# A change to a kernel

A Trainium2 kernel in Tile for eight cores. Each change is traced through the code before it is run; then its result is given, and at the end why.

## The inputs

From the reference program:

~~~python
D_MODEL = 2048
BATCH = 1
SEQ = 512
DEPTH = 1
HEAD_DIM = 64
N_Q_HEADS = 16
N_KV_HEADS = 2
Q_PER_KV = N_Q_HEADS // N_KV_HEADS
ATTN_WIDTH = N_Q_HEADS * HEAD_DIM
KV_WIDTH = N_KV_HEADS * HEAD_DIM
WINDOW = 128
BLOCK = 128
ROPE_THETA = 10000.0
CONV_WIDTH = D_MODEL - ATTN_WIDTH
CONV_GROUPS = CONV_WIDTH // HEAD_DIM
SHORT_CONV_K = 3
MIX_WIDTH = ATTN_WIDTH + CONV_WIDTH
IN_WIDTH = ATTN_WIDTH + 2 * KV_WIDTH + 3 * CONV_WIDTH
D_FF = 5632
FFN_CONV_K = 3
LN_EPS = 1e-5
DEEPNORM_ALPHA = (2 * DEPTH) ** 0.25
DEEPNORM_BETA = (8 * DEPTH) ** -0.25
NEG_INF = -1e30
kernel_name = "hymba_swa_sink_shortconv_convffn_deepnorm"
_drawn_inputs = setup_float32
def setup_float32(seed: int = 0) -> dict:
    key = jax.random.key(0)
    ks = jax.random.split(key, 12)
    f32 = jnp.float32
    x = jax.random.normal(ks[0], (BATCH, SEQ, D_MODEL), f32)
    w_in = jax.random.normal(ks[1], (DEPTH, D_MODEL, IN_WIDTH), f32) * D_MODEL ** -0.5
    attn_sinks = jax.random.normal(ks[2], (DEPTH, N_Q_HEADS), f32) * 0.5
    short_conv_w = jax.random.normal(ks[3], (DEPTH, SHORT_CONV_K, CONV_WIDTH), f32) * SHORT_CONV_K ** -0.5
    w_out = jax.random.normal(ks[4], (DEPTH, MIX_WIDTH, D_MODEL), f32) * (MIX_WIDTH ** -0.5 * DEEPNORM_BETA)
    ln1_g = 1.0 + 0.02 * jax.random.normal(ks[5], (DEPTH, D_MODEL), f32)
    ln1_b = 0.02 * jax.random.normal(ks[6], (DEPTH, D_MODEL), f32)
    ffn_w_up = jax.random.normal(ks[7], (DEPTH, D_MODEL, 2 * D_FF), f32) * D_MODEL ** -0.5
    ffn_conv_w = jax.random.normal(ks[8], (DEPTH, FFN_CONV_K, 2 * D_FF), f32) * FFN_CONV_K ** -0.5
    ffn_w_down = jax.random.normal(ks[9], (DEPTH, D_FF, D_MODEL), f32) * (D_FF ** -0.5 * DEEPNORM_BETA)
    ln2_g = 1.0 + 0.02 * jax.random.normal(ks[10], (DEPTH, D_MODEL), f32)
    ln2_b = 0.02 * jax.random.normal(ks[11], (DEPTH, D_MODEL), f32)
    return {"x": x, "w_in": w_in, "attn_sinks": attn_sinks, "short_conv_w": short_conv_w,
            "w_out": w_out, "ln1_g": ln1_g, "ln1_b": ln1_b, "ffn_w_up": ffn_w_up,
            "ffn_conv_w": ffn_conv_w, "ffn_w_down": ffn_w_down, "ln2_g": ln2_g, "ln2_b": ln2_b}
def setup_float32(seed=0):
    import zlib
    import numpy as np
    out = dict(_drawn_inputs(seed))
    spreads = {}
    factors = {'attn_sinks': 22.813, 'ln2_g': 8.208, 'ln2_b': 8.33}
    for name, (base, spread) in spreads.items():
        noise = np.random.default_rng([zlib.crc32(name.encode()), seed]).standard_normal(out[name].shape)
        drawn = base * np.exp(spread * noise) if base else spread * noise
        out[name] = __import__('jax').numpy.asarray(drawn.astype(out[name].dtype))
    for name, factor in factors.items():
        out[name] = (out[name] * factor).astype(out[name].dtype)
    return out
def setup_inputs():
    return {k: jnp.asarray(v).astype(jnp.bfloat16) for k, v in setup_float32(0).items()}
~~~

## The kernel

This version passes the check below.

~~~python
import numpy as np
import ml_dtypes
from concourse import bass, mybir
BF = mybir.dt.bfloat16
F32 = mybir.dt.float32
OP = mybir.AluOpType
AF = mybir.ActivationFunctionType
ALL = ("core_a", "core_b", "hbm")
ALPHA = 2.0 ** 0.25
EPS = 1e-5
NEG = -1e30
H = 256
def input_shard_spec():
    return {
        "w_out": (None, None, ALL),
        "ffn_w_down": (None, None, ALL),
        "short_conv_w": (None, None, ALL),
        "attn_sinks": (None, ALL),
    }
def _constants():
    mats = np.zeros((128, 4, 128), np.float32)
    mats[:, 0, :] = np.eye(128)
    for b in (0, 64):
        for i in range(32):
            mats[b + 32 + i, 1, b + i] = -1.0
            mats[b + i, 1, b + 32 + i] = 1.0
    for i in range(64):
        mats[i, 2, i] = 1.0
        mats[i, 2, 64 + i] = 1.0
    for b in (0, 64):
        for i in range(32):
            mats[32 + i, 3, b + i] = -1.0
            mats[i, 3, b + 32 + i] = 1.0
    inv = 10000.0 ** (-np.arange(32, dtype=np.float64) / 32)
    ang = np.arange(512, dtype=np.float64)[None, :] * inv[:, None]
    trig = np.stack([np.tile(np.cos(ang), (4, 1)), np.tile(np.sin(ang), (4, 1))], 1)
    return mats.astype(ml_dtypes.bfloat16), trig.astype(np.float32).astype(ml_dtypes.bfloat16)
def kernel(tc, ins, outs):
    nc = tc.nc
    PE, V, A, G, SP = nc.tensor, nc.vector, nc.scalar, nc.gpsimd, nc.sync
    x, w_in, w_up, w_dn = ins["x"], ins["w_in"], ins["ffn_w_up"], ins["ffn_w_down"]
    cw = ins["ffn_conv_w"]
    out = outs[0]
    mats_np, trig_np = _constants()
    mats_d = nc.inline_tensor(mats_np, name="c_mats")
    trig_d = nc.inline_tensor(trig_np, name="c_trig")
    from contextlib import ExitStack
    with ExitStack() as es:
        pp = es.enter_context(tc.sbuf_pool(name="pp", bufs=1))
        wp = es.enter_context(tc.sbuf_pool(name="wp", bufs=1))
        tp = es.enter_context(tc.sbuf_pool(name="tp", bufs=2))
        ps = es.enter_context(tc.psum_pool(name="ps", bufs=8))
        KB = 1024
        def bank(shape, dt, name):
            return ps.tile(shape, dt, tag="b", name=name)
        xin = wp.tile([128, 4, 2048], BF, name="xin", offset=0)
        xT = wp.tile([128, 16, 512], BF, name="xT", offset=16 * KB)
        wi = [wp.tile([128, 16, 128], BF, name=f"wi{i}", offset=(32 + 4 * i) * KB) for i in range(5)]
        HW = H + 2
        hR = [[wp.tile([128, 8, HW], BF, name=f"hR{h}{j}", offset=52 * KB + (2 * h + j) * 4160) for j in range(2)] for h in range(2)]
        mR = [pp.tile([128, 8 * 130], F32, name=f"mR{i}") for i in range(4)]
        mRv = [[mR[h * 2 + p][:].bitcast(BF)[:, 0 : 8 * H].rearrange("p (r f) -> p r f", r=8) for p in range(2)] for h in range(2)]
        oRf = [t[:].rearrange("p (r f) -> p r f", r=8) for t in mR]
        oRv = [t[:].bitcast(BF).rearrange("p (r f) -> p r f", r=8) for t in mR]
        aR = [[pp.tile([128, 8, H], BF, name=f"aR{h}{j}") for j in range(5)] for h in range(2)]
        aHt = pp.tile([128, 8, H], BF, name="aHt")
        aH = [aHt[64 * h : 64 * h + 64, :, :] for h in range(2)]
        aHc = [pp.tile([128, 4, H], BF, name=f"aHc{h}") for h in range(2)]
        sR = [pp.tile([128, 8, 4], F32, name=f"sR{h}") for h in range(2)]
        recv = [m for m in mR] + [t for r in hR for t in r] + [t for r in aR for t in r] + [aHt] + sR
        mats = pp.tile([128, 3, 128], BF, name="mats")
        identt = pp.tile([128, 128], BF, name="identt")
        trig = pp.tile([128, 2, 512], BF, name="trig")
        mask = pp.tile([128, 2, 256], BF, name="mask")
        wo = pp.tile([128, 16, 256], BF, name="wo")
        wuA = [pp.tile([128, 16, 256], BF, name=f"wuA{s}") for s in range(2)]
        KB0 = 9
        wuB0 = pp.tile([128, KB0, 960], BF, name="wuB0")
        xoT = pp.tile([128, 2, 512], BF, name="xoT")
        xoG = pp.tile([128, 2, 512], BF, name="xoG")
        vrows = pp.tile([64, 128], BF, name="vrows")
        vw = pp.tile([6, 2, 3, 128], BF, name="vw")
        vec = pp.tile([128, 72], F32, name="vec")
        gown = pp.tile([128, 4], F32, name="gown")
        sink = pp.tile([128, 2], F32, name="sink")
        sinkb = pp.tile([128, 2], BF, name="sinkb")
        kr = pp.tile([128, 640], BF, name="kr")
        vtok = pp.tile([128, 4, 64], BF, name="vtok")
        chs = pp.tile([128, 514], BF, name="chs")
        ones = pp.tile([128, 128], BF, name="ones")
        mhalf = pp.tile([128, 2], F32, name="mhalf")
        epst = pp.tile([128, 1], F32, name="epst")
        stc = pp.tile([128, 11, 2], F32, name="stc")
        pidv = V.partition_id()
        pida = A.partition_id()
        kvR = aHt
        kvs = pp.tile([128, 256], BF, name="kvs")
        pidp = PE.partition_id()
        ident = identt[:]
        es.enter_context(tc.manual_schedule(engines={mybir.EngineType.PE, mybir.EngineType.Pool, mybir.EngineType.SP, mybir.EngineType.DVE, mybir.EngineType.Activation}))
        def after(d, e):
            tc.add_manual_dep(d.ins, e.ins.name, mybir.DependencyInfo(mybir.DependencyClass.Sync, mybir.DependencyReason.DATA), reason="pace")
        paced = []
        def pace(o, i):
            d = SP.dma_start(out=o, in_=i)
            if len(paced) >= 2:
                after(d, paced[-2])
            paced.append(d)
            return d
        V.memset(ones[:], 1.0)
        V.memset(vrows[32:64, :], 0.0)
        V.memset(vw[:], 0.0)
        G.memset(identt[:], 1.0)
        G.affine_select(out=identt[:], in_=identt[:], pattern=[[1, 128]], compare_op=OP.is_equal, fill=0.0, base=0, channel_multiplier=-1)
        def load_x(h, f0, f1):
            SP.dma_start(out=xin[:, 2 * h : 2 * h + 2, f0:f1], in_=x[0, h * H : (h + 1) * H, f0:f1].rearrange("(b p) f -> p b f", p=128))
        def load_wi(i, cols, k0, k1, fn):
            o = 0
            for c0, n in cols:
                fn(wi[i][:, k0:k1, o : o + n], w_in[0, k0 * 128 : k1 * 128, bass.ds(c0, n)].rearrange("(k p) f -> p k f", p=128))
                o += n
        def plain(o, i):
            SP.dma_start(out=o, in_=i)
        load_x(0, 0, 512)
        load_x(0, 512, 1024)
        pid = SP.partition_id()
        def cw_rows(t):
            SP.dma_start(out=vw[0:5, :, t, :], in_=cw3[t, :, bass.ds(pid * 704, 640)].rearrange("s (c f) -> c s f", c=5))
        cw3 = cw[0, :, :].rearrange("t (s f) -> t s f", s=2)
        for c in range(4):
            if c > 1:
                load_x(0, c * 512, c * 512 + 512)
            load_wi(1, [(pid * 128, 128)], 4 * c, 4 * c + 4, plain)
        SP.dma_start(out=sinkb[:], in_=ins["attn_sinks"][0, :].partition_broadcast(128))
        load_wi(2, [(pid * 128 + 2304, 128)], 0, 8, plain)
        SP.dma_start(out=vrows[32:35, :], in_=ins["short_conv_w"][0, :, :])
        load_wi(2, [(pid * 128 + 2304, 128)], 8, 16, plain)
        cw_rows(0)
        load_x(1, 0, 1024)
        SP.dma_start(out=vrows[0:16, :], in_=ins["ln1_g"][0, :].rearrange("(k f) -> k f", f=128))
        load_x(1, 1024, 2048)
        SP.dma_start(out=vrows[16:32, :], in_=ins["ln1_b"][0, :].rearrange("(k f) -> k f", f=128))
        SP.dma_start(out=mats[:], in_=mats_d[:, 1:4, :])
        load_wi(0, [((pid // 4) * 64 + 1024, 64)], 0, 16, plain)
        cw_rows(1)
        SP.dma_start(out=wi[0][:, :, 64:128], in_=w_in[0, :, bass.ds((pid // 4) * 64 + 1152, 64)].rearrange("(k p) f -> p k f", p=128))
        cw_rows(2)
        SP.dma_start(out=trig[:], in_=trig_d[:, :, :])
        SP.dma_start(out=vw[5:6, 0, :, :].rearrange("p t (s f) -> p (t s) f", s=2), in_=cw3[:, :, bass.ds(pid * 704 + 640, 64)].rearrange("t s f -> (t s) f"))
        for i, c0 in ((3, 3328), (4, 1280)):
            load_wi(i, [(pid * 128 + c0, 128)], 0, 8, pace)
            load_wi(i, [(pid * 128 + c0, 128)], 8, 16, pace)
        for q in range(2):
            pace(wo[:, q * 8 : q * 8 + 8, :], ins["w_out"][0, q * 1024 : q * 1024 + 1024, :].rearrange("(k p) f -> p k f", p=128))
        for q in range(2):
            for s in range(2):
                pace(wuA[s][:, q * 8 : q * 8 + 8, :], w_up[0, q * 1024 : q * 1024 + 1024, bass.ds(pid * 704 + 5632 * s, 256)].rearrange("(k p) f -> p k f", p=128))
        def load_wuB(t, k0, ka, kb):
            for s in range(2):
                pace(t[:, ka - k0 : kb - k0, s * 512 : s * 512 + 448], w_up[0, ka * 128 : kb * 128, bass.ds(pid * 704 + 5632 * s + 256, 448)].rearrange("(k p) f -> p k f", p=128))
        V.memset(kvs[:, 192:256], 0.0)
        V.memset(epst[:], EPS)
        V.memset(mhalf[:], -0.5)
        V.memset(kr[:, 0:128], 0.0)
        V.memset(chs[:, 0:2], 0.0)
        G.memset(mask[:], 0.0)
        G.memset(mask[:, 0, 0:128], NEG)
        G.affine_select(out=mask[:], in_=mask[:], pattern=[[0, 2], [1, 256]], compare_op=OP.is_gt, fill=NEG, base=0, channel_multiplier=-1)
        G.affine_select(out=mask[:], in_=mask[:], pattern=[[0, 2], [-1, 256]], compare_op=OP.is_ge, fill=NEG, base=128, channel_multiplier=1)
        dmy = pp.tile([128, 2], F32, name="dmy")
        A.activation(dmy[:], mhalf[:], AF.Exp)
        nsem = 1 + 4 + 6 + 12 + 4
        cc = es.enter_context(tc.collective(replica_groups=[list(range(8))], shared_outs=[t[:] for t in recv], sems=nsem))
        sem_i = [0]
        def gather(dst, src, acq):
            s = cc.sems[sem_i[0]]
            sem_i[0] += 1
            inc = cc.remote_dma_broadcast_einops(dst, src, remote_sem=s, repeat="R p f -> S p R f")
            cc.wait_inc(s, 16, acquire=[acq])
        def copy_to(eng, o, i):
            if eng is A:
                A.activation(o, i, AF.Copy)
            else:
                V.tensor_copy(o, i)
        def trc(h, c):
            t = bank([128, 4, H], BF, f"xt{h}{c}")
            for kk in range(4):
                for b in range(2):
                    PE.transpose(t[:, kk, b * 128 : b * 128 + 128], xin[:, 2 * h + b, (4 * c + kk) * 128 : (4 * c + kk + 1) * 128], ident)
            copy_to((V, A)[c % 2], xT[:, 4 * c : 4 * c + 4, h * H : (h + 1) * H], t[:])
        def proj_part(t, i, h, k0, k1):
            for k in range(k0, k1):
                PE.matmul(t[:], wi[i][:, k, :], xT[:, k, h * H : (h + 1) * H], start=(k == 0), stop=(k == 15))
        def proj(i, h):
            t = bank([128, H], F32, f"pj{i}{h}")
            for k in range(16):
                PE.matmul(t[:], wi[i][:, k, :], xT[:, k, h * H : (h + 1) * H], start=(k == 0), stop=(k == 15))
            return t
        def cosv(h):
            return trig[:, 0, h * H : (h + 1) * H]
        def sinv(h):
            return trig[:, 1, h * H : (h + 1) * H]
        def kv_send():
            t = bank([128, 128], F32, "kvp")
            q4 = pidp % 4
            for k in range(16):
                PE.matmul(t[:], wi[0][:, k, :], xT[:, k, bass.ds(q4 * 128, 128)], start=(k == 0), stop=(k == 15))
            kvb = tp.tile([128, 128], BF, tag="kvb", bufs=1)
            A.activation(kvb[:], t[:], AF.Copy)
            return kvb
        def kv_send2(kvb):
            kd = bank([128, 2, 128], F32, "kd")
            PE.matmul(kd[:, 0, :], mats[:, 1, :], kvb[:], start=True, stop=True)
            PE.matmul(kd[:, 1, :], mats[:, 2, :], kvb[:], start=True, stop=True)
            vt = bank([128, 128], BF, "vt")
            PE.transpose(vt[:], kvb[:], ident)
            A.activation(kvs[:, 128:192], vt[:, 64:128], AF.Copy)
            v4 = pidv % 4
            t1 = tp.tile([128, 128], BF, tag="k1", bufs=1)
            t2 = tp.tile([128, 128], BF, tag="k2", bufs=1)
            V.tensor_tensor(t1[:], kd[:, 0, :], trig[:, 0, bass.ds(v4 * 128, 128)], op=OP.mult)
            V.tensor_tensor(t2[:], kd[:, 1, :], trig[:, 1, bass.ds(v4 * 128, 128)], op=OP.mult)
            V.tensor_tensor(kvs[:, 0:128], t1[:], t2[:], op=OP.add)
            gather(kvR[:], kvs[:], kvR[:])
        def kv_recv():
            V.tensor_copy(kr[:, 128:640].rearrange("p (a b) -> p a b", a=4), kvR[:, bass.ds((pidv // 4) * 4, 4), 0:128])
            A.activation(vtok[:], kvR[:, bass.ds((pida // 4) * 4, 4), 128:192], AF.Copy)
        def q_cast(h, t):
            qb = tp.tile([128, H], BF, tag="qb")
            A.activation(qb[:], t[:], AF.Copy, scale=0.125)
            return qb
        def q_post(h, qb):
            qd = bank([128, H], F32, f"qd{h}")
            PE.matmul(qd[:], mats[:, 0, :], qb[:], start=True, stop=True)
            t1 = tp.tile([128, H], BF, tag="t1")
            t2 = tp.tile([128, H], BF, tag="t2")
            qr = tp.tile([128, H], BF, tag="qr")
            V.tensor_tensor(t1[:], qb[:], cosv(h), op=OP.mult)
            V.tensor_tensor(t2[:], qd[:], sinv(h), op=OP.mult)
            V.tensor_tensor(qr[:], t1[:], t2[:], op=OP.add)
            return qr
        def scores(h, qr):
            ss = wp.tile([128, 2, 2, 256], F32, name=f"ss{h}", offset=4 * KB * h)
            mx = tp.tile([128, 4], F32, tag="mx")
            for hd in range(2):
                sp = bank([128, 2, 256], F32, f"sp{h}{hd}")
                for b in range(2):
                    PE.matmul(sp[:, b, :], qr[hd * 64 : hd * 64 + 64, b * 128 : (b + 1) * 128],
                              kr[hd * 64 : hd * 64 + 64, (2 * h + b) * 128 : (2 * h + b) * 128 + 256], start=True, stop=True)
                for b in range(2):
                    V.tensor_tensor_reduce(out=ss[:, hd, b, :], in0=sp[:, b, :], in1=mask[:, h + b if h == 0 else 1, :],
                                           scale=1.0, scalar=sink[:, hd : hd + 1], op0=OP.add, op1=OP.max,
                                           accum_out=mx[:, hd * 2 + b : hd * 2 + b + 1])
            return ss, mx
        def softmax(h, ss, mx):
            ng = tp.tile([128, 4], F32, tag="ng")
            ek = tp.tile([128, 4], F32, tag="ek")
            sm = tp.tile([128, 4], F32, tag="sm")
            pu = wp.tile([128, 4, 256], BF, name=f"pu{h}", offset=(8 + 2 * h) * KB)
            V.tensor_scalar(ng[:], mx[:], -1.0, None, op0=OP.mult)
            for hd in range(2):
                for b in range(2):
                    u = hd * 2 + b
                    A.activation(pu[:, u, :], ss[:, hd, b, :], AF.Exp, bias=ng[:, u : u + 1], accum_out=sm[:, u : u + 1])
                A.activation(ek[:, 2 * hd : 2 * hd + 2], ng[:, 2 * hd : 2 * hd + 2], AF.Exp, bias=sink[:, hd : hd + 1])
            return pu, sm, ek
        def probs(pu, sm, ek):
            dn = tp.tile([128, 4], F32, tag="dn")
            V.tensor_tensor(dn[:], sm[:], ek[:], op=OP.add)
            rc = tp.tile([128, 4], F32, tag="rc")
            V.reciprocal(rc[:], dn[:])
            for u in range(4):
                V.tensor_scalar(pu[:, u, :], pu[:, u, :], rc[:, u : u + 1], None, op0=OP.mult)
            return pu
        def ptr(h, pn):
            pT = wp.tile([128, 8, 128], BF, name=f"pT{h}", offset=(12 + 2 * h) * KB)
            t = bank([128, 8, 128], BF, f"pt{h}")
            for u in range(4):
                for kb in range(2):
                    PE.transpose(t[:, u * 2 + kb, :], pn[:, u, kb * 128 : (kb + 1) * 128], ident)
            V.tensor_copy(pT[:, 0:4, :], t[:, 0:4, :])
            A.activation(pT[:, 4:8, :], t[:, 4:8, :], AF.Copy)
            return pT
        def pv(h, pT):
            o = bank([128, H], F32, f"pv{h}")
            for hd in range(2):
                for b in range(2):
                    kbs = [kb for kb in range(2) if 2 * h + b - 1 + kb >= 0]
                    for kb in kbs:
                        PE.matmul(o[hd * 64 : hd * 64 + 64, b * 128 : (b + 1) * 128], vtok[:, 2 * h + b - 1 + kb, :],
                                  pT[:, (hd * 2 + b) * 2 + kb, :], start=(kb == kbs[0]), stop=(kb == kbs[-1]))
            ma = tp.tile([128, H], BF, tag="ma")
            A.activation(ma[:], o[:], AF.Copy)
            gather(mRv[h][0], ma[:], mR[2 * h][:])
        def conv_c(h, t):
            cb = tp.tile([128, H], BF, tag="cb")
            A.activation(cb[:], t[:], AF.Copy)
            return cb
        def conv_h(h, t, cb):
            b0 = h * H
            V.tensor_tensor(chs[:, 2 + b0 : 2 + b0 + H], t[:], cb[:], op=OP.mult)
            y1 = tp.tile([128, H], BF, tag="y1", bufs=3)
            A.activation(y1[:], chs[:, 2 + b0 : 2 + b0 + H], AF.Copy, scale=vec[:, 70:71])
            return y1
        def conv_h2(h, y1):
            b0 = h * H
            y2 = tp.tile([128, H], BF, tag="y2", bufs=2)
            y3 = tp.tile([128, H], BF, tag="y2", bufs=2)
            V.scalar_tensor_tensor(y2[:], chs[:, 1 + b0 : 1 + b0 + H], vec[:, 69:70], y1[:], op0=OP.mult, op1=OP.add)
            V.scalar_tensor_tensor(y3[:], chs[:, b0 : b0 + H], vec[:, 68:69], y2[:], op0=OP.mult, op1=OP.add)
            return y3
        def conv_b(h, t, y3):
            mc = tp.tile([128, H], BF, tag="mc", bufs=2)
            V.tensor_tensor(mc[:], t[:], y3[:], op=OP.mult)
            gather(mRv[h][1], mc[:], mR[2 * h + 1][:])
        wm = bank([128, 128], F32, "warm")
        for i in range(22):
            PE.matmul(wm[:], ones[:], ones[:], start=True, stop=True)
        tq0 = bank([128, H], F32, "q0")
        trc(0, 0)
        trc(0, 1)
        proj_part(tq0, 1, 0, 0, 4)
        trc(0, 2)
        proj_part(tq0, 1, 0, 4, 8)
        trc(0, 3)
        proj_part(tq0, 1, 0, 8, 12)
        proj_part(tq0, 1, 0, 12, 16)
        qbA = q_cast(0, tq0)
        t = proj(2, 0)
        cbA = conv_c(0, t)
        for c in range(4):
            trc(1, c)
        kvb = kv_send()
        t = proj(1, 1)
        V.tensor_copy(sink[:], sinkb[:])
        kv_send2(kvb)
        qbB = q_cast(1, t)
        qrA = q_post(0, qbA)
        t = proj(2, 1)
        qrB = q_post(1, qbB)
        cbB = conv_c(1, t)
        A.activation(xoT[:], xT[:, bass.ds(pida * 2, 2), :], AF.Copy, scale=ALPHA)
        vp = bank([128, 128], BF, "vp")
        for i in range(6):
            PE.transpose(vp[:, i * 6 : i * 6 + 6], vw[:, i % 2, i // 2, :], identt[0:6, 0:6])
        PE.transpose(vp[:, 64:128], vrows[:], identt[0:64, 0:64])
        V.tensor_copy(vec[:, 0:36], vp[:, 0:36])
        V.tensor_copy(vec[:, 36:71], vp[:, 64:99])
        th = proj(3, 0)
        kv_recv()
        scA = scores(0, qrA)
        smA = softmax(0, *scA)
        scB = scores(1, qrB)
        y1A = conv_h(0, th, cbA)
        smB = softmax(1, *scB)
        th = proj(3, 1)
        pnA = probs(*smA)
        y3A = conv_h2(0, y1A)
        t = proj(4, 0)
        conv_b(0, t, y3A)
        pTA = ptr(0, pnA)
        y1B = conv_h(1, th, cbB)
        t = bank([128, H], F32, "pj41")
        proj_part(t, 4, 1, 0, 8)
        pv(0, pTA)
        pnB = probs(*smB)
        y3B = conv_h2(1, y1B)
        proj_part(t, 4, 1, 8, 16)
        conv_b(1, t, y3B)
        pTB = ptr(1, pnB)
        V.tensor_copy(gown[:, 0:2], vec[:, bass.ds(pidv * 2 + 36, 2)])
        V.tensor_copy(gown[:, 2:4], vec[:, bass.ds(pidv * 2 + 52, 2)])
        for j in range(2):
            V.tensor_scalar(xoG[:, j, :], xoT[:, j, :], gown[:, j : j + 1], None, op0=OP.mult)
        for j in range(2):
            V.tensor_scalar(hR[0][j][:, :, H : H + 1], vec[:, 36 + j : 52 : 2].rearrange("p (r o) -> p r o", o=1), -1.0, None, op0=OP.mult)
            V.tensor_copy(hR[0][j][:, :, H + 1 : H + 2], vec[:, 52 + j : 68 : 2].rearrange("p (r o) -> p r o", o=1))
        wd = wp.tile([128, 44, 256], BF, name="wd", offset=16 * KB)
        us = [wp.tile([128, 516], BF, name=f"us{c}", offset=16 * KB + 44 * 512 + c * 1056) for c in range(11)]
        x1o = wp.tile([128, 2, 512], BF, name="x1o", offset=50 * KB)
        for c in range(11):
            V.memset(us[c][:, 0:2], 0.0)
        last_mm = [None]
        def op_mm(t, h, j, p):
            for i in range(8):
                last_mm[0] = PE.matmul(t[:], wo[:, p * 8 + i, j * 128 : (j + 1) * 128], mRv[h][p][:, i, :], start=(p == 1 and i == 0), stop=(p == 0 and i == 7))
        def oproj(h, j, t):
            op_mm(t, h, j, 0)
            hg = tp.tile([128, H], BF, tag="hg")
            V.scalar_tensor_tensor(hg[:], t[:], gown[:, j : j + 1], xoG[:, j, h * H : (h + 1) * H], op0=OP.mult, op1=OP.add)
            gather(hR[h][j][:, :, 0:H], hg[:], hR[h][j][:])
            hb = tp.tile([128, H], BF, tag=f"hb{j}")
            V.tensor_tensor(hb[:], xoT[:, j, h * H : (h + 1) * H], t[:], op=OP.add)
            sq = tp.tile([128, H], BF, tag=f"sq{j}", bufs=1)
            A.activation(sq[:], hb[:], AF.Square)
            return hb, sq
        def stats(h, hs):
            t = bank([128, 4], F32, f"st{h}")
            for tb in range(2):
                for s in range(2):
                    for j in range(2):
                        PE.matmul(t[:, tb * 2 + s : tb * 2 + s + 1], hs[j][s][:, tb * 128 : (tb + 1) * 128], ones[:, 0:1], start=(j == 0), stop=(j == 1))
            sf = tp.tile([128, 4], F32, tag="sf")
            A.activation(sf[:], t[:], AF.Copy)
            gather(sR[h][:], sf[:], sR[h][:])
        def rstd_of(tot, n, tag):
            me = tp.tile([128, n, 2], F32, tag=tag + "me")
            V.tensor_scalar(me[:], tot, 1.0 / 2048, None, op0=OP.mult)
            m2 = tp.tile([128, n], F32, tag=tag + "m2")
            V.tensor_tensor(m2[:], me[:, :, 0], me[:, :, 0], op=OP.mult)
            va = tp.tile([128, n], F32, tag=tag + "va")
            V.scalar_tensor_tensor(va[:], me[:, :, 1], EPS, m2[:], op0=OP.add, op1=OP.subtract)
            rs = tp.tile([128, n], F32, tag=tag + "rs")
            G.tensor_tensor(rs[:], va[:], mhalf[:, 0:n], op=OP.pow)
            mr = tp.tile([128, n], F32, tag=tag + "mr")
            V.tensor_tensor(mr[:], me[:, :, 0], rs[:], op=OP.mult)
            return rs, mr
        def ln1_scale(h):
            tot = tp.tile([128, 2, 2], F32, tag="tot")
            V.tensor_reduce(tot[:].rearrange("p a b -> p (a b)"), sR[h][:].rearrange("p r c -> p c r"), axis=mybir.AxisListType.X, op=OP.add)
            rs, mr = rstd_of(tot[:], 2, "l1")
            dg = tp.tile([128, 4, 128], BF, tag="dg", bufs=1)
            for i, v in enumerate((rs, mr)):
                for tb in range(2):
                    V.tensor_scalar(dg[:, i * 2 + tb, :], ident, v[:, tb : tb + 1], None, op0=OP.mult)
            return dg
        def ln1_bc(h, dg):
            t = bank([128, 2, H], F32, f"bc{h}")
            for i in range(2):
                for tb in range(2):
                    PE.matmul(t[:, i, tb * 128 : (tb + 1) * 128], ones[:], dg[:, i * 2 + tb, :], start=True, stop=True)
            bc = tp.tile([128, 2, H], BF, tag="bc")
            V.tensor_copy(bc[:, 0, :], t[:, 0, :])
            A.activation(bc[:, 1, :], t[:, 1, :], AF.Copy)
            return bc
        def own_x1(h, bc, hs):
            for j in range(2):
                w = x1o[:, j, h * H : (h + 1) * H]
                V.tensor_tensor(w, hs[j][0][:], bc[:, 0, :], op=OP.mult)
                V.tensor_tensor(w, w, bc[:, 1, :], op=OP.subtract)
                V.tensor_scalar(w, w, gown[:, j : j + 1], gown[:, 2 + j : 3 + j], op0=OP.mult, op1=OP.add)
        KO = [r * 2 + j for j in range(2) for r in range(8)]
        def wslice(c, k):
            s, j = divmod(c, 5)
            if c < 10 and j < 2:
                return wuA[s][:, k, j * 128 : j * 128 + 128]
            t, kk = (wuB0, k) if k < KB0 else (wuB1, k - KB0)
            o = 384 if c == 10 else s * 512 + (j - 2) * 128
            return t[:, kk, o : o + 128]
        def up_mm(c, h):
            n = HW if h == 0 else H
            t = bank([128, HW], F32, f"up{h}{c}")
            for i, k in enumerate(KO):
                PE.matmul(t[:, 0:n], wslice(c, k), hR[h][k % 2][:, k // 2, 0:n], start=(i == 0), stop=(i == 15))
            return t
        def cvec(c, tap):
            i = tap * 12 + (5 if c == 10 else c if c < 5 else c + 1)
            return vec[:, i : i + 1]
        pend = []
        va_of = {}
        def flush_a():
            if pend:
                c, h, v0 = pend[0]
                b0 = h * H
                v1 = tp.tile([128, H], BF, tag="y2", bufs=2)
                V.scalar_tensor_tensor(v1[:], us[c][:, 1 + b0 : 1 + b0 + H], cvec(c, 1), v0[:], op0=OP.mult, op1=OP.add)
                pend[0] = (c, h, v1)
        def flush_b():
            if not pend:
                return
            c, h, v1 = pend.pop()
            b0 = h * H
            v2 = tp.tile([128, H], BF, tag="y1", bufs=3)
            V.scalar_tensor_tensor(v2[:], us[c][:, b0 : b0 + H], cvec(c, 0), v1[:], op0=OP.mult, op1=OP.add)
            sa = tp.tile([128, H], BF, tag="qb")
            if c < 5:
                A.activation(sa[:], v2[:], AF.Silu)
                va_of[h] = sa
            elif c < 10:
                at = tp.tile([128, H], BF, tag="ma")
                V.tensor_tensor(at[:], va_of[h][:], v2[:], op=OP.mult)
                gather(aR[h][c - 5][:], at[:], aR[h][c - 5][:])
            else:
                A.activation(sa[64:128, :], v2[0:64, :], AF.Silu)
                att = tp.tile([128, H], BF, tag="mc", bufs=2)
                at = att[64 * h : 64 * h + 64, :]
                V.tensor_tensor(at, sa[64:128, :], v2[64:128, :], op=OP.mult)
                gather(aH[h], at, aH[h])
        def conv_u(c, h, t, bc):
            b0 = h * H
            if h == 0:
                V.tensor_copy(stc[:, c, :], t[:, H : H + 2])
            z = tp.tile([128, H], BF, tag="t1")
            m = tp.tile([128, H], BF, tag="t2")
            v0 = tp.tile([128, H], BF, tag="qr")
            u = us[c][:, 2 + b0 : 2 + b0 + H]
            A.activation(m[:], bc[:, 1, :], AF.Identity, scale=stc[:, c, 0:1], bias=stc[:, c, 1:2])
            V.tensor_tensor(z[:], t[:, 0:H], bc[:, 0, :], op=OP.mult)
            flush_a()
            V.tensor_tensor(u, z[:], m[:], op=OP.add)
            A.activation(v0[:], u, AF.Copy, scale=cvec(c, 2))
            flush_b()
            pend.append((c, h, v0))
        def half_copy(h):
            av = aH[h].rearrange("p (i e) f -> p e i f", e=2)
            V.tensor_copy(aHc[h][0:64, :, :], av[:, 0, :, :])
            V.tensor_copy(aHc[h][64:128, :, :], av[:, 1, :, :])
        tA = [bank([128, H], F32, f"opA{j}") for j in range(2)]
        op_mm(tA[0], 0, 0, 1)
        pv(1, pTB)
        A.activation(dmy[:], mhalf[:], AF.Silu)
        op_mm(tA[1], 0, 1, 1)
        hsA = [oproj(0, j, tA[j]) for j in range(2)]
        tB = [bank([128, H], F32, f"opB{j}") for j in range(2)]
        op_mm(tB[0], 1, 0, 1)
        op_mm(tB[1], 1, 1, 1)
        stats(0, hsA)
        hsB = [oproj(1, j, tB[j]) for j in range(2)]
        wuB1 = wp.tile([128, 16 - KB0, 960], BF, name="wuB1", offset=0)
        after(tc_first := SP.dma_start(out=wuB0[:, 0:5, 0:448], in_=w_up[0, 0:640, bass.ds(pid * 704 + 256, 448)].rearrange("(k p) f -> p k f", p=128)), last_mm[0])
        paced.append(tc_first)
        pace(wuB0[:, 0:5, 512:960], w_up[0, 0:640, bass.ds(pid * 704 + 5632 + 256, 448)].rearrange("(k p) f -> p k f", p=128))
        load_wuB(wuB0, 0, 5, 9)
        load_wuB(wuB1, KB0, KB0, 13)
        load_wuB(wuB1, KB0, 13, 16)
        for r in range(8):
            pace(wd[:, r * 5 : r * 5 + 5, :], w_dn[0, r * 704 : r * 704 + 640, :].rearrange("(j p) f -> p j f", p=128))
        wdv = w_dn[0, :, :].rearrange("(i e q) f -> e q i f", i=4, e=2)
        for e in range(2):
            pace(wd[e * 64 : e * 64 + 64, 40:44, :], wdv[e, 640:704, :, :])
        ta = up_mm(0, 0)
        dgA = ln1_scale(0)
        stats(1, hsB)
        tg = up_mm(5, 0)
        bcA = ln1_bc(0, dgA)
        conv_u(0, 0, ta, bcA)
        ta = up_mm(1, 0)
        conv_u(5, 0, tg, bcA)
        dgB = ln1_scale(1)
        tg = up_mm(6, 0)
        bcB = ln1_bc(1, dgB)
        conv_u(1, 0, ta, bcA)
        conv_u(6, 0, tg, bcA)
        for c in (0, 5, 1, 6):
            t = up_mm(c, 1)
            conv_u(c, 1, t, bcB)
        for j in range(2, 5):
            for c in (j, 5 + j):
                t = up_mm(c, 0)
                conv_u(c, 0, t, bcA)
            if j == 2:
                for w in (wuB0, wuB1):
                    V.tensor_copy(w[:, :, 448:512], w[:, :, 896:960])
        for h in range(2):
            t = up_mm(10, h)
            conv_u(10, h, t, (bcA, bcB)[h])
        own_x1(0, bcA, hsA)
        for j in range(2, 5):
            for c in (j, 5 + j):
                t = up_mm(c, 1)
                conv_u(c, 1, t, bcB)
            if j == 2:
                own_x1(1, bcB, hsB)
                half_copy(0)
            if j == 3:
                half_copy(1)
        flush_a()
        flush_b()
        A.activation(dmy[:], epst[:].to_broadcast([128, 2]), AF.Sqrt)
        x1t = wp.tile([128, 4, 256], BF, name="x1t", offset=13 * KB + 512)
        xp = bank([128, 4, 256], BF, "x1ps")
        for tb in range(4):
            for j in range(2):
                PE.transpose(xp[:, tb, j * 128 : (j + 1) * 128], x1o[:, j, tb * 128 : (tb + 1) * 128], ident)
        A.activation(x1t[:], xp[:], AF.Copy)
        gb = wp.tile([128, 2, 2048], BF, name="gb", offset=52 * KB)
        SP.dma_start(out=gb[:, 0, :], in_=ins["ln2_g"][0, :].partition_broadcast(128))
        SP.dma_start(out=gb[:, 1, :], in_=ins["ln2_b"][0, :].partition_broadcast(128))
        def down(tb):
            h, o0 = tb // 2, (tb % 2) * 128
            t = bank([128, 256], F32, f"dn{tb}")
            n = 0
            for j in range(5):
                for r in range(8):
                    PE.matmul(t[:], aR[h][j][:, r, o0 : o0 + 128], wd[:, r * 5 + j, :], start=(n == 0), stop=False)
                    n += 1
            for i in range(4):
                PE.matmul(t[:], aHc[h][:, i, o0 : o0 + 128], wd[:, 40 + i, :], start=False, stop=(i == 3))
            of = tp.tile([128, 130], F32, tag="ho")
            o = of[:].bitcast(BF)
            V.scalar_tensor_tensor(o[:, 0:256], x1t[:, tb, :], ALPHA, t[:], op0=OP.mult, op1=OP.add, accum_out=of[:, 128:129])
            sq = tp.tile([128, 256], BF, tag="cb")
            A.activation(sq[:], o[:, 0:256], AF.Square, accum_out=of[:, 129:130])
            gather(oRf[tb], of[:], mR[tb][:])
        def ln2_stats(tb):
            tot = tp.tile([128, 2], F32, tag="tot2")
            V.tensor_reduce(tot[:], oRf[tb][:, :, 128:130].rearrange("p r c -> p c r"), axis=mybir.AxisListType.X, op=OP.add)
            m2 = tp.tile([128, 1], F32, tag="l2m2")
            V.tensor_scalar(m2[:], tot[:, 0:1], tot[:, 0:1], 1.0 / 2048, op0=OP.mult, op1=OP.mult)
            va = tp.tile([128, 1], F32, tag="l2va")
            V.tensor_scalar(va[:], tot[:, 1:2], m2[:, 0:1], 0.0, op0=OP.subtract, op1=OP.max)
            sd = tp.tile([128, 1], F32, tag="l2sd")
            A.activation(sd[:], va[:], AF.Sqrt, bias=epst[:, 0:1], scale=1.0 / 2048)
            me = tp.tile([128, 1], F32, tag="l2me")
            V.tensor_scalar(me[:], tot[:, 0:1], 1.0 / 2048, None, op0=OP.mult)
            rs = tp.tile([128, 1], F32, tag="l2rs")
            V.reciprocal(rs[:], sd[:])
            nb = tp.tile([128, 1], F32, tag="l2nb")
            V.scalar_tensor_tensor(nb[:], me[:], -1.0, rs[:], op0=OP.mult, op1=OP.mult)
            return me, rs, nb
        stg = {}
        def ln2_z(eng, tb, r0, r1, me, rs, nb):
            if tb not in stg:
                stg[tb] = wp.tile([128, 8, 256], BF, name=f"so{tb}", offset=(60 + 4 * (tb % 2)) * KB + 256)
            y = stg[tb][:, r0:r1, :]
            if eng is V:
                V.tensor_scalar(y, oRv[tb][:, r0:r1, 0:256], me[:, 0:1], rs[:, 0:1], op0=OP.subtract, op1=OP.mult)
            else:
                A.activation(y, oRv[tb][:, r0:r1, 0:256], AF.Identity, scale=rs[:, 0:1], bias=nb[:, 0:1])
        def ln2_gb(eng, tb, r0, r1):
            y = stg[tb][:, r0:r1, :]
            n = r1 - r0
            gg, bb = [gb[:, i, r0 * 256 : r1 * 256].rearrange("p (r f) -> p r f", r=n) for i in range(2)]
            eng.tensor_tensor(y, y, gg, op=OP.mult)
            eng.tensor_tensor(y, y, bb, op=OP.add)
        def ln2_store(tb, r0, r1):
            SP.dma_start(out=out[0, tb * 128 : (tb + 1) * 128, r0 * 256 : r1 * 256], in_=stg[tb][:, r0:r1, :].rearrange("p r f -> p (r f)"))
        def ln2_piece(eng, tb, r0, r1, m):
            ln2_z(eng, tb, r0, r1, *m)
            ln2_gb(V, tb, r0, r1)
            ln2_store(tb, r0, r1)
        down(0)
        down(1)
        m = ln2_stats(0)
        ln2_piece(A, 0, 0, 4, m)
        ln2_piece(A, 0, 4, 8, m)
        m = ln2_stats(1)
        down(2)
        ln2_piece(A, 1, 0, 4, m)
        ln2_piece(A, 1, 4, 8, m)
        m = ln2_stats(2)
        ln2_piece(V, 2, 0, 2, m)
        down(3)
        ln2_piece(A, 2, 2, 5, m)
        ln2_piece(A, 2, 5, 8, m)
        m = ln2_stats(3)
        ln2_z(A, 3, 7, 8, *m)
        ln2_gb(G, 3, 7, 8)
        ln2_piece(V, 3, 0, 2, m)
        ln2_piece(A, 3, 2, 4, m)
        ln2_piece(A, 3, 4, 7, m)
        ln2_store(3, 7, 8)
~~~

## The check

Each version is built for the chip and then run in the instruction-level simulator with its race detector on. The run must end, and the outputs must be finite and agree with the reference within bounds. A version can fail by a data race, a semaphore race, a deadlock, NaN or inf, wrong values, a read of memory that it has not written, or a refusal by the build. The simulator fills memory that was never written with NaN and refuses most reads of bytes that still belong to an earlier tile. Tile gives a tile its slot at its first write; tiles of one tag take their slots in the order in which the code first writes them, while other ready work may be reordered; a deadlock over slots is found when the kernel is built. The race detector takes semaphore waits and drains, with what follows from them, as order. Queue order serves between TensorE's matmuls and transposes, except in the row-tile case below; on another engine it does not order a compute instruction's write after an earlier compute instruction's read, whatever the distance. It also counts as data races, when nothing orders them, two engines on one PSUM bank and 32-partition quadrant, reads included; two matmuls from different row tiles of one tiling mode into one bank and quadrant; and two Pool instructions in which different Q7 cores both read or both write the same 16 partitions, the cores being counted from each operand's start partition. A wait on an engine's compute instruction covers its earlier compute instructions. Most reads of SBUF or PSUM bytes last written under another tensor's name are refused, padding included.

## Change 1, to the kernel above

~~~diff
--- before.py
+++ after.py
@@ -91,13 +91,13 @@
         mhalf = pp.tile([128, 2], F32, name="mhalf")
         epst = pp.tile([128, 1], F32, name="epst")
         stc = pp.tile([128, 11, 2], F32, name="stc")
+        kvR = aHt
+        kvs = pp.tile([128, 256], BF, name="kvs")
+        ident = identt[:]
+        es.enter_context(tc.manual_schedule(engines={mybir.EngineType.PE, mybir.EngineType.Pool, mybir.EngineType.SP, mybir.EngineType.DVE, mybir.EngineType.Activation}))
+        pidp = PE.partition_id()
         pidv = V.partition_id()
         pida = A.partition_id()
-        kvR = aHt
-        kvs = pp.tile([128, 256], BF, name="kvs")
-        pidp = PE.partition_id()
-        ident = identt[:]
-        es.enter_context(tc.manual_schedule(engines={mybir.EngineType.PE, mybir.EngineType.Pool, mybir.EngineType.SP, mybir.EngineType.DVE, mybir.EngineType.Activation}))
         def after(d, e):
             tc.add_manual_dep(d.ins, e.ins.name, mybir.DependencyInfo(mybir.DependencyClass.Sync, mybir.DependencyReason.DATA), reason="pace")
         paced = []
@@ -123,12 +123,13 @@
             SP.dma_start(out=o, in_=i)
         load_x(0, 0, 512)
         load_x(0, 512, 1024)
+        load_x(0, 1024, 1536)
         pid = SP.partition_id()
         def cw_rows(t):
             SP.dma_start(out=vw[0:5, :, t, :], in_=cw3[t, :, bass.ds(pid * 704, 640)].rearrange("s (c f) -> c s f", c=5))
         cw3 = cw[0, :, :].rearrange("t (s f) -> t s f", s=2)
         for c in range(4):
-            if c > 1:
+            if c > 2:
                 load_x(0, c * 512, c * 512 + 512)
             load_wi(1, [(pid * 128, 128)], 4 * c, 4 * c + 4, plain)
         SP.dma_start(out=sinkb[:], in_=ins["attn_sinks"][0, :].partition_broadcast(128))
@@ -240,38 +241,41 @@
             V.tensor_tensor(qr[:], t1[:], t2[:], op=OP.add)
             return qr
         def scores(h, qr):
-            ss = wp.tile([128, 2, 2, 256], F32, name=f"ss{h}", offset=4 * KB * h)
-            mx = tp.tile([128, 4], F32, tag="mx")
+            sps = []
             for hd in range(2):
                 sp = bank([128, 2, 256], F32, f"sp{h}{hd}")
                 for b in range(2):
                     PE.matmul(sp[:, b, :], qr[hd * 64 : hd * 64 + 64, b * 128 : (b + 1) * 128],
                               kr[hd * 64 : hd * 64 + 64, (2 * h + b) * 128 : (2 * h + b) * 128 + 256], start=True, stop=True)
-                for b in range(2):
-                    V.tensor_tensor_reduce(out=ss[:, hd, b, :], in0=sp[:, b, :], in1=mask[:, h + b if h == 0 else 1, :],
-                                           scale=1.0, scalar=sink[:, hd : hd + 1], op0=OP.add, op1=OP.max,
-                                           accum_out=mx[:, hd * 2 + b : hd * 2 + b + 1])
-            return ss, mx
-        def softmax(h, ss, mx):
-            ng = tp.tile([128, 4], F32, tag="ng")
-            ek = tp.tile([128, 4], F32, tag="ek")
-            sm = tp.tile([128, 4], F32, tag="sm")
-            pu = wp.tile([128, 4, 256], BF, name=f"pu{h}", offset=(8 + 2 * h) * KB)
-            V.tensor_scalar(ng[:], mx[:], -1.0, None, op0=OP.mult)
-            for hd in range(2):
-                for b in range(2):
-                    u = hd * 2 + b
-                    A.activation(pu[:, u, :], ss[:, hd, b, :], AF.Exp, bias=ng[:, u : u + 1], accum_out=sm[:, u : u + 1])
-                A.activation(ek[:, 2 * hd : 2 * hd + 2], ng[:, 2 * hd : 2 * hd + 2], AF.Exp, bias=sink[:, hd : hd + 1])
-            return pu, sm, ek
-        def probs(pu, sm, ek):
-            dn = tp.tile([128, 4], F32, tag="dn")
-            V.tensor_tensor(dn[:], sm[:], ek[:], op=OP.add)
-            rc = tp.tile([128, 4], F32, tag="rc")
-            V.reciprocal(rc[:], dn[:])
-            for u in range(4):
-                V.tensor_scalar(pu[:, u, :], pu[:, u, :], rc[:, u : u + 1], None, op0=OP.mult)
-            return pu
+                sps.append(sp)
+            return sps
+        sm_t = {}
+        def smx_a(h, hd, sp):
+            if hd == 0:
+                sm_t[h] = [wp.tile([128, 2, 2, 256], F32, name=f"ss{h}", offset=4 * KB * h),
+                           wp.tile([128, 4, 256], BF, name=f"pu{h}", offset=(8 + 2 * h) * KB)]
+                for tag in ("mx", "ng", "ek", "sm", "dn"):
+                    w = tp.tile([128, 4], F32, tag=tag, name=tag)
+                    sm_t[h].append(w)
+            ss, pu, mx, ng, ek, sm, dn = sm_t[h]
+            u = slice(2 * hd, 2 * hd + 2)
+            for b in range(2):
+                V.tensor_tensor_reduce(out=ss[:, hd, b, :], in0=sp[:, b, :], in1=mask[:, h + b if h == 0 else 1, :],
+                                       scale=1.0, scalar=sink[:, hd : hd + 1], op0=OP.add, op1=OP.max,
+                                       accum_out=mx[:, hd * 2 + b : hd * 2 + b + 1])
+            V.tensor_scalar(ng[:, u], mx[:, u], -1.0, None, op0=OP.mult)
+            for b in range(2):
+                i = hd * 2 + b
+                A.activation(pu[:, i, :], ss[:, hd, b, :], AF.Exp, bias=ng[:, i : i + 1], accum_out=sm[:, i : i + 1])
+            A.activation(ek[:, u], ng[:, u], AF.Exp, bias=sink[:, hd : hd + 1])
+        def smx_b(h, hd):
+            ss, pu, mx, ng, ek, sm, dn = sm_t[h]
+            u = slice(2 * hd, 2 * hd + 2)
+            V.tensor_tensor(dn[:, u], sm[:, u], ek[:, u], op=OP.add)
+            V.reciprocal(dn[:, u], dn[:, u])
+            for b in range(2):
+                i = hd * 2 + b
+                V.tensor_scalar(pu[:, i, :], pu[:, i, :], dn[:, i : i + 1], None, op0=OP.mult)
         def ptr(h, pn):
             pT = wp.tile([128, 8, 128], BF, name=f"pT{h}", offset=(12 + 2 * h) * KB)
             t = bank([128, 8, 128], BF, f"pt{h}")
@@ -304,8 +308,8 @@
             return y1
         def conv_h2(h, y1):
             b0 = h * H
-            y2 = tp.tile([128, H], BF, tag="y2", bufs=2)
-            y3 = tp.tile([128, H], BF, tag="y2", bufs=2)
+            y2 = tp.tile([128, H], BF, tag="y2", bufs=3)
+            y3 = tp.tile([128, H], BF, tag="y2", bufs=3)
             V.scalar_tensor_tensor(y2[:], chs[:, 1 + b0 : 1 + b0 + H], vec[:, 69:70], y1[:], op0=OP.mult, op1=OP.add)
             V.scalar_tensor_tensor(y3[:], chs[:, b0 : b0 + H], vec[:, 68:69], y2[:], op0=OP.mult, op1=OP.add)
             return y3
@@ -313,6 +317,10 @@
             mc = tp.tile([128, H], BF, tag="mc", bufs=2)
             V.tensor_tensor(mc[:], t[:], y3[:], op=OP.mult)
             gather(mRv[h][1], mc[:], mR[2 * h + 1][:])
+        last_mm = [None]
+        def op_mm(t, h, j, p):
+            for i in range(8):
+                last_mm[0] = PE.matmul(t[:], wo[:, p * 8 + i, j * 128 : (j + 1) * 128], mRv[h][p][:, i, :], start=(p == 1 and i == 0), stop=(p == 0 and i == 7))
         wm = bank([128, 128], F32, "warm")
         for i in range(22):
             PE.matmul(wm[:], ones[:], ones[:], start=True, stop=True)
@@ -330,13 +338,15 @@
         cbA = conv_c(0, t)
         for c in range(4):
             trc(1, c)
+        t = proj(1, 1)
+        qbB = q_cast(1, t)
         kvb = kv_send()
-        t = proj(1, 1)
         V.tensor_copy(sink[:], sinkb[:])
+        t = bank([128, H], F32, "c1")
+        proj_part(t, 2, 1, 0, 4)
         kv_send2(kvb)
-        qbB = q_cast(1, t)
         qrA = q_post(0, qbA)
-        t = proj(2, 1)
+        proj_part(t, 2, 1, 4, 16)
         qrB = q_post(1, qbB)
         cbB = conv_c(1, t)
         A.activation(xoT[:], xT[:, bass.ds(pida * 2, 2), :], AF.Copy, scale=ALPHA)
@@ -347,27 +357,37 @@
         V.tensor_copy(vec[:, 0:36], vp[:, 0:36])
         V.tensor_copy(vec[:, 36:71], vp[:, 64:99])
         th = proj(3, 0)
+        y1A = conv_h(0, th, cbA)
+        y3A = conv_h2(0, y1A)
         kv_recv()
-        scA = scores(0, qrA)
-        smA = softmax(0, *scA)
-        scB = scores(1, qrB)
-        y1A = conv_h(0, th, cbA)
-        smB = softmax(1, *scB)
         th = proj(3, 1)
-        pnA = probs(*smA)
-        y3A = conv_h2(0, y1A)
-        t = proj(4, 0)
-        conv_b(0, t, y3A)
-        pTA = ptr(0, pnA)
+        spA = scores(0, qrA)
+        spB = scores(1, qrB)
         y1B = conv_h(1, th, cbB)
-        t = bank([128, H], F32, "pj41")
-        proj_part(t, 4, 1, 0, 8)
+        smx_a(0, 0, spA[0])
+        smx_a(0, 1, spA[1])
+        y3B = conv_h2(1, y1B)
+        smx_a(1, 0, spB[0])
+        smx_b(0, 0)
+        tbA = proj(4, 0)
+        conv_b(0, tbA, y3A)
+        smx_a(1, 1, spB[1])
+        smx_b(0, 1)
+        tbB = proj(4, 1)
+        conv_b(1, tbB, y3B)
+        smx_b(1, 0)
+        pTA = ptr(0, sm_t[0][1])
+        smx_b(1, 1)
+        tA = [bank([128, H], F32, f"opA{j}") for j in range(2)]
+        tB = [bank([128, H], F32, f"opB{j}") for j in range(2)]
+        op_mm(tA[0], 0, 0, 1)
         pv(0, pTA)
-        pnB = probs(*smB)
-        y3B = conv_h2(1, y1B)
-        proj_part(t, 4, 1, 8, 16)
-        conv_b(1, t, y3B)
-        pTB = ptr(1, pnB)
+        pTB = ptr(1, sm_t[1][1])
+        op_mm(tA[1], 0, 1, 1)
+        pv(1, pTB)
+        A.activation(dmy[:], mhalf[:], AF.Silu)
+        op_mm(tB[0], 1, 0, 1)
+        op_mm(tB[1], 1, 1, 1)
         V.tensor_copy(gown[:, 0:2], vec[:, bass.ds(pidv * 2 + 36, 2)])
         V.tensor_copy(gown[:, 2:4], vec[:, bass.ds(pidv * 2 + 52, 2)])
         for j in range(2):
@@ -380,10 +400,6 @@
         x1o = wp.tile([128, 2, 512], BF, name="x1o", offset=50 * KB)
         for c in range(11):
             V.memset(us[c][:, 0:2], 0.0)
-        last_mm = [None]
-        def op_mm(t, h, j, p):
-            for i in range(8):
-                last_mm[0] = PE.matmul(t[:], wo[:, p * 8 + i, j * 128 : (j + 1) * 128], mRv[h][p][:, i, :], start=(p == 1 and i == 0), stop=(p == 0 and i == 7))
         def oproj(h, j, t):
             op_mm(t, h, j, 0)
             hg = tp.tile([128, H], BF, tag="hg")
@@ -462,7 +478,7 @@
             if pend:
                 c, h, v0 = pend[0]
                 b0 = h * H
-                v1 = tp.tile([128, H], BF, tag="y2", bufs=2)
+                v1 = tp.tile([128, H], BF, tag="y2", bufs=3)
                 V.scalar_tensor_tensor(v1[:], us[c][:, 1 + b0 : 1 + b0 + H], cvec(c, 1), v0[:], op0=OP.mult, op1=OP.add)
                 pend[0] = (c, h, v1)
         def flush_b():
@@ -505,17 +521,10 @@
             av = aH[h].rearrange("p (i e) f -> p e i f", e=2)
             V.tensor_copy(aHc[h][0:64, :, :], av[:, 0, :, :])
             V.tensor_copy(aHc[h][64:128, :, :], av[:, 1, :, :])
-        tA = [bank([128, H], F32, f"opA{j}") for j in range(2)]
-        op_mm(tA[0], 0, 0, 1)
-        pv(1, pTB)
-        A.activation(dmy[:], mhalf[:], AF.Silu)
-        op_mm(tA[1], 0, 1, 1)
         hsA = [oproj(0, j, tA[j]) for j in range(2)]
-        tB = [bank([128, H], F32, f"opB{j}") for j in range(2)]
-        op_mm(tB[0], 1, 0, 1)
-        op_mm(tB[1], 1, 1, 1)
+        hsB = [oproj(1, 0, tB[0])]
         stats(0, hsA)
-        hsB = [oproj(1, j, tB[j]) for j in range(2)]
+        hsB.append(oproj(1, 1, tB[1]))
         wuB1 = wp.tile([128, 16 - KB0, 960], BF, name="wuB1", offset=0)
         after(tc_first := SP.dma_start(out=wuB0[:, 0:5, 0:448], in_=w_up[0, 0:640, bass.ds(pid * 704 + 256, 448)].rearrange("(k p) f -> p k f", p=128)), last_mm[0])
         paced.append(tc_first)
@@ -538,11 +547,12 @@
         conv_u(5, 0, tg, bcA)
         dgB = ln1_scale(1)
         tg = up_mm(6, 0)
+        conv_u(1, 0, ta, bcA)
+        t0 = up_mm(0, 1)
         bcB = ln1_bc(1, dgB)
-        conv_u(1, 0, ta, bcA)
         conv_u(6, 0, tg, bcA)
         for c in (0, 5, 1, 6):
-            t = up_mm(c, 1)
+            t = up_mm(c, 1) if c else t0
             conv_u(c, 1, t, bcB)
         for j in range(2, 5):
             for c in (j, 5 + j):
@@ -630,8 +640,8 @@
             ln2_gb(V, tb, r0, r1)
             ln2_store(tb, r0, r1)
         down(0)
+        m = ln2_stats(0)
         down(1)
-        m = ln2_stats(0)
         ln2_piece(A, 0, 0, 4, m)
         ln2_piece(A, 0, 4, 8, m)
         m = ln2_stats(1)
@@ -639,14 +649,15 @@
         ln2_piece(A, 1, 0, 4, m)
         ln2_piece(A, 1, 4, 8, m)
         m = ln2_stats(2)
+        down(3)
         ln2_piece(V, 2, 0, 2, m)
-        down(3)
         ln2_piece(A, 2, 2, 5, m)
         ln2_piece(A, 2, 5, 8, m)
         m = ln2_stats(3)
-        ln2_z(A, 3, 7, 8, *m)
-        ln2_gb(G, 3, 7, 8)
+        ln2_z(A, 3, 6, 8, *m)
+        for r in (6, 7):
+            ln2_gb(G, 3, r, r + 1)
         ln2_piece(V, 3, 0, 2, m)
         ln2_piece(A, 3, 2, 4, m)
-        ln2_piece(A, 3, 4, 7, m)
-        ln2_store(3, 7, 8)
+        ln2_store(3, 6, 8)
+        ln2_piece(A, 3, 4, 6, m)
~~~

### Trace

1. Hunks in order.
   - `pidp`, `pidv` and `pida` move inside `manual_schedule`; a third x load is issued before SP's partition id.
   - `softmax`/`probs` become `smx_a`/`smx_b` per head pair. Tag `rc` goes, and `dn` is inverted in place. `ss`, `pu`, `mx`, `ng`, `ek`, `sm` and `dn` live in `sm_t`.
   - Tag `y2` goes from 2 to 3 slots; `op_mm`/`last_mm` move up.
   - Q1 projection and cast go ahead of `kv_send`; `c1` is split around `kv_send2`.
   - The attention and conv middle is reordered, with the four `opA`/`opB` groups starting earlier.
   - `oproj(1, 0)` now precedes `stats(0, hsA)`.
   - `up_mm(0, 1)` is issued early as `t0`.
   - LN2 order changes, and Pool takes r = 6 and 7 of tb 3.

2. x loads. Columns 0, 512 and 1024 are loaded up front; `if c > 2` leaves only c = 3, columns 1536 to 2048. All four quarters load once. The id reads are now inside the manual schedule, where `pid = SP.partition_id()` already was, and every use of them is later.

3. SBUF space. `y2` grows by 512 bytes, so the total is needed. Slots are rounded up to 32 bytes.
   - `wp` ends at 52 KiB + 4·4160 = 69888; so1 and so3 end there too (64 KiB + 256 + 4096).
   - `pp`: mR 16640, aR 40960, aHt 4096, aHc 4096, sR 256, mats 768, identt 256, trig 2048, mask 1024, wo 8192, wuA 16384, wuB0 17280, xoT and xoG 4096, vrows 256, vw 1536, vec 288, kr 1280, vtok 512, chs 1056, ones 256, kvs 512, stc 96, and six small tiles at 32 = 192. Sum 122080.
   - `tp`: kvb/k1/k2 768; qb, t1, t2, qr 4096; five softmax tags 320; ma, cb, mc, hg 4096; y1 1536; y2 1536; hb 2048; sq 1024; sf and tot 128; the l1 tags 320; dg 1024; bc 2048; ho 1088; the tot2/l2 tags 448. Sum 20480.
   - Total 212448. The Trainium skill's SBUF page gives about 208 KiB usable, so only a few hundred bytes remain. It fits, narrowly.

4. Could `y2` run out of slots? VectorE's order is y2A, y3A (`conv_h2(0, y1A)`), then y2B, y3B, then `conv_b(0, tbA, y3A)`. With slots a, b, c: y2A in a, y3A in b, y2B in c, and y3B takes a, since y2A's only reader made y3A earlier. Two slots would have stuck here, because y3A is read after y3B is written. All three call sites of the tag say `bufs=3`.

5. New softmax. `sm_t[h]` holds ss, pu, then mx, ng, ek, sm, dn, and the unpacking has that order. For hd = 0, `u` is 0:2; for hd = 1, 2:4. The reduce writes `mx[:, hd * 2 + b]`, the exponentials write `sm[:, i]`, and `ek[:, u]` is written before `smx_b` reads both. Columns 0 to 3 of each are therefore written before being read. `V.reciprocal(dn[:, u], dn[:, u])` has identical input and output patterns, so no partial overlap. Each `smx_b` scales two of the four `pu` planes, and `ptr` comes after both: `smx_b(0, 1)` precedes `ptr(0, ...)`, and `smx_b(1, 1)` precedes `ptr(1, ...)`. Each tag sees two tiles for two slots. The mask index is unchanged.

6. PSUM through the middle. First writes after vp: pj30, pj31, sp00, sp01, sp10, sp11, pj40, pj41, pt0, opA0, pv0, pt1, opA1, pv1, opB0, opB1. `tA` and `tB` are created early, but a slot is taken at the first write. With pj31 and four sp banks live, five of eight are used; with pj40 and pj41 at most seven. Later the four op banks plus pt and pv make at most eight, and pt and pv drain without the op groups. Row tiles 0 and 64 of the scores go to separate `sp{h}{hd}` banks. `op_mm` starts on p = 1, i = 0 and stops on p = 0, i = 7, with each group alone in its bank, so no other `first_mm` clears its bits.

7. Engine cycles in the middle? VectorE: chs0, y2A, y3A, kr, chs1, `smx_a(0,*)`, y2B, y3B, `smx_a(1,0)`, `smx_b(0,0)`, mcA, and so on. ScalarE: y1A, vtok, y1B, then exponentials in the same head order. y2B needs y1B, which needs chs1, earlier on VectorE. `smx_b(0,0)` needs exponentials queued after y1B. TensorE runs pj31 before the scores, which wait for kr, which needs only the KV gather. `op_mm(tA[0], 0, 0, 1)` waits for the gather of mcA, sent before it on every core. No wait points backwards.

8. Gather order is now kv, mc0, mc1, ma0, ma1, with destinations mR[1], mR[3], mR[0], mR[2]. Semaphores are taken by call index, identically on all cores, and the count stays 27. `op_mm(..., 0)` still follows both `pv` calls. `vec` is filled before `conv_h(0, th, cbA)`.

9. `c1`: k 0 to 4, then 4 to 16, with start at k = 0 and stop at k = 15; kd, vt and qd0 are in other banks. `conv_c(1, t)` reads the completed group. `qb` holds qbA and qbB in two slots.

10. `oproj(1, 0)` before `stats(0)`: tag `sq0` has `bufs=1`. Does the second square wait on its own consumer? ScalarE order is sqA0, sqA1, sqB0, then the `sf` copy. sqB0 needs the slot of sqA0, freed by the `stats(0)` matmuls. TensorE issues p = 0 of tB[0], then `stats(0)`, which needs hbA, sqA0, sqA1 and a free bank. sqA1 is ahead of sqB0 on ScalarE, and the matmuls never wait for sqB0. Thus sqB0 merely stalls. `hb0` has two slots. `oproj(1, 1)` follows `stats(0)` as usual, so no slot cycle forms. This is the one place where a slot is freed by code printed later.

11. `t0`. TensorE: up(1,0), up(6,0), up(0,1), bc1. Live banks are at most four. `conv_u(1, 0, ta, bcA)` moving ahead of `ln1_bc(1)` needs only bcA. In the loop c = 0 takes `t0`, the others call `up_mm`, so 22 groups remain. `dg`'s single slot is freed by `ln1_bc(0, dgA)` before dgB.

12. LN2. `ln2_stats(0)` ahead of `down(1)` waits for a gather already issued by `down(0)`. Likewise `down(3)` ahead of the tb 2 pieces blocks nothing they need sent. `ho` slot reuse waits for earlier gathers. For tb 3, pieces 0:2, 2:4, 4:6 and 6:8 cover all rows, with `ln2_store(3, 6, 8)` after both Pool loops. Pool operands are SBUF, start at partition 0 and keep each Q7 core on its own lanes. so3 over so1 waits for so1's stores.

13. Weighing. No certain fault appears. The riskiest new access is ScalarE's write of sqB0 into the only `sq0` slot, closed by `stats(0, hsA)` depending only on earlier ScalarE work. The second risk is the SBUF slack of only a few hundred bytes. The forecast is that the version passes.

Verdict before the run: it passes the check (chance of passing: 80 in 100).

### Result

The version passed the check.

## Why change 1 passed

A near version deadlocked:

~~~text
concourse.bass_interp.DeadlockException: Deadlock detected!
Tile y3_544 (needed by I-546, InstTensorScalarPtr from kernel.py::314) is waiting for a slot of tag 'y2' of pool 'tp' (bufs=2); all of that tag's slots are held by y2_543, y3_487.
If the tiles on a line above must be live at the same time, raise bufs= for their tag or give some of them another tag.
Core 0, ins I-554, InstCustomDveAnt from kernel.py::263 deadlocked waiting for instruction I-546, InstTensorScalarPtr from kernel.py::314 to start in instruction I-554
Core 0, ins I-555, InstCustomDveAnt from kernel.py::263 deadlocked waiting for instruction I-554, InstCustomDveAnt from kernel.py::263 to start in instruction I-555
[cut]
~~~

From that version to this one:

~~~diff
--- before.py
+++ after.py
@@ -309,6 +309,6 @@
         def conv_h2(h, y1):
             b0 = h * H
-            y2 = tp.tile([128, H], BF, tag="y2", bufs=2)
-            y3 = tp.tile([128, H], BF, tag="y2", bufs=2)
+            y2 = tp.tile([128, H], BF, tag="y2", bufs=3)
+            y3 = tp.tile([128, H], BF, tag="y2", bufs=3)
             V.scalar_tensor_tensor(y2[:], chs[:, 1 + b0 : 1 + b0 + H], vec[:, 69:70], y1[:], op0=OP.mult, op1=OP.add)
             V.scalar_tensor_tensor(y3[:], chs[:, b0 : b0 + H], vec[:, 68:69], y2[:], op0=OP.mult, op1=OP.add)
@@ -479,5 +479,5 @@
                 c, h, v0 = pend[0]
                 b0 = h * H
-                v1 = tp.tile([128, H], BF, tag="y2", bufs=2)
+                v1 = tp.tile([128, H], BF, tag="y2", bufs=3)
                 V.scalar_tensor_tensor(v1[:], us[c][:, 1 + b0 : 1 + b0 + H], cvec(c, 1), v0[:], op0=OP.mult, op1=OP.add)
                 pend[0] = (c, h, v1)
~~~

The version holds because tag `y2` now has three slots. The reordering puts `y3B = conv_h2(1, y1B)` ahead of `conv_b(0, tbA, y3A)`, so on VectorE the first half's y3 is still unread when the second half's y2 and y3 are written. Live at that point are y3A, y2B and y3B: three tiles. With `bufs=3`, y3B takes the slot of y2A, whose only reader wrote y3A earlier on the same queue.

The near version differs only in `bufs=2` on the three `y2` lines. Its message says `y3_544` waits for a slot while `y2_543, y3_487` hold both. Those are y2B, which is read only by the instruction that writes `y3_544`, and y3A, which is read only by `V.tensor_tensor(mc[:], t[:], y3[:], op=OP.mult)` in `conv_b(0, ...)`. The latter is printed after y3B's write on VectorE, whose order `manual_schedule` fixes, so the slot can never come free. The later `InstCustomDveAnt` entries wait behind I-546.

The rule comes from the message: tiles of one tag that must be live together need that many slots. In the kernel before the change, `conv_b(0, t, y3A)` preceded `y3B = conv_h2(1, y1B)`, so two slots sufficed.

On a chip. No chip run of this version is shown, and a pass in the simulator leaves that open.

The trace in hindsight. The forecast was right. Step 4 decided it: it walked slots a, b, c and stated that two would stick "because y3A is read after y3B is written", exactly the near version's message. Step 6's count holds: opA0 follows all of pt0 on TensorE, and pt0's last transposes wait for `smx_b(0, 1)`, by which time VectorE has read pj31, the four sp banks and pj40. Step 1's "per head pair" is wrong: each `smx_a` or `smx_b` call handles one head `hd`. Step 11's "at most four" holds only once bc1 is written; when up(0,1) is written, up(0,0), up(5,0) and bc0 may still be unread too, which eight banks still hold. Step 8's "destinations mR[1], mR[3], mR[0], mR[2]" recounts correctly, and the semaphore count is still 27. Step 3's sum rests on an assumed 32-byte rounding; the pass settles that the tiles fit, not the bytes that remain. The pass also settles the doubt in step 10 about the single `sq0` slot.

To carry over. When a reordering under a fixed schedule issues a second producer ahead of the first one's last reader, count the tiles of that tag live together and compare with `bufs` at every call site of the tag.
